# A change to a kernel

A Trainium2 kernel in raw Bass. Each change is traced through the code before it is run; then its result is given, and at the end why.

## The inputs

From the reference program:

~~~python
D_MODEL = 1024
BATCH = 1
SEQ = 256
DEPTH = 2
CTX_LEN = 256
GRID_W = 64
N_MIXERS = 2
N_HEADS = 8
HEAD_DIM = 64
V_DIM = 2 * HEAD_DIM
QK_WIDTH = N_HEADS * 2 * HEAD_DIM
V_WIDTH = N_HEADS * V_DIM
ROPE_THETA = 10000.0
ROPE_PAIRS = HEAD_DIM // 4
N_FOURIER_GROUPS = 4
FOURIER_GROUP = D_MODEL // N_FOURIER_GROUPS
D_FF = 2816
N_MOD = 9
Q_BLOCK = 128
EPS = 1e-6
N_ATTN_LAYERS = (DEPTH + N_MIXERS - 1) // N_MIXERS
N_FOURIER_LAYERS = DEPTH // N_MIXERS
DEPTH_2 = 1
CHUNK = 64
SB_BLOCK = 128
SB_HEADS = 8
SB_HEAD_DIM = 64
SB_WIDTH = SB_HEADS * SB_HEAD_DIM
RET_HEADS = 8
RET_QK_DIM = 64
RET_V_DIM = 128
RET_QK_WIDTH = RET_HEADS * RET_QK_DIM
RET_V_WIDTH = RET_HEADS * RET_V_DIM
IN_COLS = 3 * SB_WIDTH + 2 * RET_QK_WIDTH + 2 * RET_V_WIDTH
N_BRANCHES = 2
ROPE_BASE = 10000.0
N_GROUPS = 4
EXPERTS_PER_GROUP = 4
N_EXPERTS = N_GROUPS * EXPERTS_PER_GROUP
TOP_K_IN_GROUP = 2
D_FF_EXPERT = 512
_drawn_inputs = setup_inputs
def setup_inputs(seed=0):
    out = dict(first_inputs(seed))
    for name, value in second_inputs(seed + 1).items():
        if name != "x":
            out[name + "_2"] = value
    return out
def setup_inputs(seed=0):
    import zlib
    import numpy as np
    out = dict(_drawn_inputs(seed))
    spreads = {}
    factors = {'attn_q_g': 3.68,
     'attn_k_g': 4.026,
     'attn_lam_q1': 3.816,
     'attn_lam_k1': 5.071,
     'attn_lam_q2': 3.929,
     'attn_lam_k2': 8.0,
     'norm_mix_g_2': 2.679,
     'b_gate_2': 6.304,
     'ret_norm_g_2': 5.062,
     'norm_ffn_g_2': 3.184,
     'b_group_router_2': 4.149,
     'b_expert_router_2': 4.061,
     'norm_final_g_2': 2.841}
    for name, (base, spread) in spreads.items():
        noise = np.random.default_rng([zlib.crc32(name.encode()), seed]).standard_normal(out[name].shape)
        drawn = base * np.exp(spread * noise) if base else spread * noise
        out[name] = __import__('jax').numpy.asarray(drawn.astype(out[name].dtype))
    for name, factor in factors.items():
        out[name] = (out[name] * factor).astype(out[name].dtype)
    return out
~~~

## The kernel

This version passes the check below. Parts that the changes do not touch are left out, as marked.

~~~python
from contextlib import ExitStack
import numpy as np
import concourse.bass as bass
from concourse import mybir
F32 = mybir.dt.float32
F32R = mybir.dt.float32r
ALU = mybir.AluOpType
ACT = mybir.ActivationFunctionType
AX_X = mybir.AxisListType.X
P = 128
D = 1024
KD = D // P
SEQ = 256
CTX = 256
BOTH = SEQ + CTX
X_COLS = slice(CTX, BOTH)
# ... lines 17 to 26 left out
MOD_FIRST = 3 * D // MOD_W
# ... lines 28 to 99 left out
LINE = 64
TURN, PHASE = 256, 0
SKEW = TURN - LINE
NORM_W = BOTH + TURN // 4
H_COLS = slice(CTX - LINE // 4, BOTH - LINE // 4)
SHIFT_COLS = 2
X_SHIFT = slice(CTX, BOTH + SHIFT_COLS)
N_COLS_LATE = SEQ + SHIFT_COLS
# ... lines 108 to 145 left out
    before = (i[:, None] < i[None, :]).astype(np.float32)
# ... lines 147 to 203 left out
def stream():
    def ffn(name):
        for t, size in enumerate(THIRDS):
            yield f"{name}.up{t}", 2 * size // U, KD
            yield f"{name}.down{t}", KD // U, size
# ... lines 209 to 228 left out
def build(nc, t, out):
# ... lines 230 to 234 left out
    with ExitStack() as ctx:
# ... lines 236 to 252 left out
        xs = sb("xs", KD * BOTH)
# ... lines 254 to 256 left out
        nhi = sb("nhi", KD * NORM_W, F32R, at=nhi_at + SKEW)
        nlo = sb("nlo", KD * BOTH, F32R, at=nlo_at + SKEW)
# ... lines 259 to 270 left out
        modc = sb("modc", 3 * 72)
        acol = sb("acol", 3 * 24)
# ... lines 273 to 279 left out
        sq = sb("sq", 2 * BOTH)
# ... lines 281 to 284 left out
        rstd = sb("rstd", BOTH)
# ... lines 286 to 288 left out
        hf = sb("hf", 2 * BOTH)
        to_phase()
        region = place[0]
        hhi = sb("hhi", KD * BOTH, F32R)
        hlo = sb("hlo", KD * BOTH, F32R)
# ... lines 294 to 398 left out
        hhi_ready = sem("hhi_ready")
        hlo_ready = sem("hlo_ready")
# ... lines 401 to 414 left out
        f_ready = sem("f_ready")
        var_ready = sem("var_ready")
        rstd_ready = sem("rstd_ready")
        nt_ready = sem("nt_ready")
        nhi_ready = sem("nhi_ready")
        nlo_ready = sem("nlo_ready")
# ... lines 421 to 517 left out
        def col(name, k=0):
            at = VEC[name] + k
            return cols[:, at:at + 1]
# ... lines 521 to 536 left out
        def chunk(x, c, width=None, part=slice(0, BOTH)):
            width = width or (NORM_W if x is nhi else BOTH)
            w = (part.stop if part.stop is not None else width) - (part.start or 0)
            return x[:, bass.ds(c * width + (part.start or 0), w)]
# ... lines 541 to 566 left out
        def tok(T):
            return slice(BOTH - T, BOTH)
        def k128(w):
            return w.rearrange("(k p) n -> p k n", p=P)
        def run(eng, rounds, body, peel_first=False):
# ... lines 572 to 575 left out
            if rounds - 1 - first >= 2:
                with eng.Fori(first, rounds - 1) as i:
                    body(i, False)
            else:
                for i in range(first, rounds - 1):
                    body(i, False)
# ... lines 582 to 591 stand in the diff
        def spectrum(g, tc):
            return yt[:, (2 * g + tc) * SPEC_W:(2 * g + tc + 1) * SPEC_W]
        def edge_rows(x):
            return x[P - 1:P, :].rearrange("p (k n) -> p k n", k=KD)[:, FOURIER_GROUPS:, H_COLS]
        def frequencies(x, g):
            at = g * BOTH + H_COLS.start
            return x[:, at:at + SEQ + 1]
        def turned_tokens(x, g):
            at = g * BOTH + H_COLS.start
            return x[0:P - 1, at + SEQ:at:-1]
        def shift_column(rest):
            return nhi[:, :].rearrange("p (k n) -> p k n", k=KD)[:, :, BOTH + rest:BOTH + rest + 1]
        def shift_of(c, s):
            at = 72 * c + 24 * s
            return modc[:, at:at + KD].unsqueeze(2)
        S = {}
# ... lines 608 to 645 left out
        def _(sp):
# ... lines 647 to 707 left out
            def late_units(js):
                for j in js:
# ... lines 710 to 713 left out
                    l, m, dst, landed_, _ = row_unit(MOD_FIRST + j)
                    mod_unit(l, m, dst[:, :], landed_)
            def ffn(name, w_gu, w_d, mods=False, ahead=None):
                at = 0
                for th, size in enumerate(THIRDS):
                    if ahead:
                        ahead(th)
                    r0, rounds, _ = ph[f"{name}.up{th}"]
                    cuts = MOD_CUTS[th] if mods else (0, rounds)
                    for i0, i1 in zip(cuts, cuts[1:]):
                        if r0 + i0 == 0:
                            continue
                        def up(i):
                            for u in range(U):
                                slab(i + r0, u, KD, cols_of(w_gu, 2 * i + (at + u // 2 + (D_FF // P if u % 2 else 0))))
                                if mods:
                                    mod_load(i + r0, u, r0 + i0)
                                    if r0 + i0 == 1:
                                        gate_units(U + u)
                        if i1 - i0 > 1:
                            with sp.Fori(i0, i1) as i:
                                up(i)
                        else:
                            up(i0)
                    r0, rounds, _ = ph[f"{name}.down{th}"]
                    for i in range(rounds):
                        for u in range(U):
                            c = U * i + u
                            if mods and th == len(THIRDS) - 1:
                                late_units({KD - 2: (0, 1), KD - 1: (2, 3)}.get(c, ()))
                            slab(r0 + i, u, size, k128(w_d[at * P:(at + size) * P, :])[:, :, c * P:(c + 1) * P])
                            if mods:
                                mod_load(r0 + i, u, r0 + i)
                    at += size
            ffn("l0f1", t["ffn1_w_gu"][0], t["ffn1_w_d"][0], mods=True)
            def plain(name, w, c0, nk=KD, after=None):
                r0, rounds, _ = ph[name]
# ... lines 751 to 852 left out
        def _(act):
            link_at = [0]
            def link(ins):
                link_at[0] += 1
                ins.then_inc(act_link, 1)
                act.wait_ge(act_link, link_at[0])
            def split_hi(r, u, nk, wait_done=True):
# ... lines 860 to 862 left out
                nc.scalar.activation(hi[:, u * SLOT:u * SLOT + nk * P], raw[:, u * SLOT:u * SLOT + nk * P], ACT.Copy).then_inc(hi_ready, 1)
            def plain(name, side=None, squares=None, mods=None, late=None):
                r0, rounds, nk = ph[name]
                def body(i, last):
                    for u in range(U):
# ... lines 868 to 878 left out
                        if squares:
                            square(squares[0], squares[1], U * i + u, U * (r0 + i) + u + 1)
                        if late:
                            late_hi(late, U * i + u)
# ... lines 883 to 886 left out
                if side or squares or mods is not None:
# ... lines 888 to 891 left out
            def mod_scale(r, u, lowest):
# ... lines 893 to 895 left out
                for k in range(MOD_SCALED):
                    at = (u * KD + k) * MOD_W
                    ins = nc.scalar.activation(modw[:, at:at + MOD_W], modw[:, at:at + MOD_W], ACT.Copy, scale=csil[:, k:k + 1])
                ins.then_inc(mod_scaled, 1)
            def row_copy(batch):
                if FIRST_QUADS <= batch < LATE_ROWS:
                    act.wait_ge(mod_summed, min(ROW_BATCH * (batch - FIRST_QUADS + 1), QUADS))
                else:
                    act.wait_ge(mod_rows, batch + 1 if batch < FIRST_QUADS else FIRST_QUADS + batch - LATE_ROWS + 1)
# ... lines 905 to 916 stand in the diff
                if s == FOURIER_NORM:
                    nc.scalar.activation(xf[:, k * SEQ:(k + 1) * SEQ], chunk(xs, k, part=X_COLS), ACT.Copy, scale=gain(k)).then_inc(S["xf_ready"], 1)
                    return
                if k == 0 and set_ is not None:
                    nc.scalar.activation(shift_column(0), shift_of(*set_), ACT.Copy)
                nc.scalar.activation(chunk(nhi, k, part=X_COLS), chunk(xs, k, part=X_COLS), ACT.Copy, scale=gain(k)).then_inc(nhi_ready, 1)
            def hidden_pair_late(r, p, h, j, split0, split1):
                act.wait_ge(evacuated, U * r + 2 * p + 2)
                nc.scalar.activation(sg[:, p * BOTH:p * BOTH + SEQ], nt[:, p * BOTH:p * BOTH + SEQ], ACT.Silu, bias=bcol[:, 2 * p:2 * p + 1]).then_inc(sg_ready, 1)
                split0()
# ... lines 927 to 934 stand in the diff
                    def up(i, last):
                        n_k = next_nk(key) if last else nk
                        for p in range(2):
                            def split(u):
# ... lines 939 to 946 stand in the diff
                                    mod_scale(i + r0, 2, r0)
                                    split(3)
                                hidden_pair(i + r0, p, T, 2 * i + p, lambda: split_hi(i + (r0 + 1), 2, n_k), scale_and_split)
                            else:
# ... lines 951 to 962 stand in the diff
                          side=(lambda c: row_copy(BATCH_COPY_AT[U * ph[f"{name}.down{th}"][0] + c])
                                if U * ph[f"{name}.down{th}"][0] + c in BATCH_COPY_AT else None) if mods else None)
            def square(s, T, k, after):
                if after:
                    act.wait_ge(evacuated, after)
# ... lines 968 to 971 left out
                nc.scalar.activation(sq[:, (k % 2) * BOTH:(k % 2) * BOTH + T], chunk(xs, k, part=tok(T)), ACT.Square).then_inc(sq_ready, 1)
            def norm_root(s, T):
                act.wait_ge(var_ready, 2 * s + 2)
                nc.scalar.activation(rstd[:, 0:T], rv_[:, 0:T], ACT.Sqrt).then_inc(rstd_ready, 1)
            def norm_hi(s, T, shift, between=None):
                for k in range(KD):
                    if between:
                        between(k)
                    act.wait_ge(nt_ready, scaled_before(s) + k + 1)
                    src = nt[:, (k % 2) * BOTH:(k % 2) * BOTH + T]
                    halves = list(zip(shift(k), (T - SEQ, 0)))
                    for b, at in halves:
                        ins = nc.scalar.activation(chunk(wide_hi, k, part=slice(BOTH - T + at, BOTH - T + at + SEQ)), src[:, at:at + SEQ], ACT.Identity, bias=b)
                    ins.then_inc(nhi_ready, 1)
            def mod_shift(sets, s):
                return lambda k: [modc[:, 72 * c + 24 * s + k:72 * c + 24 * s + k + 1] for c in sets]
            def mod_late(s, c, part):
                return s, lambda k: acol[:, 24 * c + 8 * part + k:24 * c + 8 * part + k + 1], (c, part)
# ... lines 990 to 998 left out
            nc.scalar.activation(rstd[:, 0:4], rv_[:, 0:4], ACT.Sqrt).then_inc(rstd_ready, 1)
# ... lines 1000 to 1003 left out
            def first_hi(k):
# ... lines 1005 to 1007 left out
                for c in range(2):
                    at = CTX * (1 - c)
                    ins = nc.scalar.activation(chunk(wide_hi, k, part=slice(at, at + SEQ)), src[:, at:at + SEQ], ACT.Identity,
                                               bias=modc[:, 72 * c + k:72 * c + k + 1], scale=acol[:, 24 * c + k:24 * c + k + 1])
                ins.then_inc(nhi_ready, 1)
# ... lines 1013 to 1049 left out
            def q_root():
                act.wait_ge(S["qk_var"], 4)
                nc.scalar.activation(tq[:, BOTH:BOTH + 4 * HEADS], tr[:, BOTH:BOTH + 4 * HEADS], ACT.Sqrt, scale=1.0 / 64).then_inc(S["qk_rstd"], 1)
# ... lines 1053 to 1061 left out
            def keep_v(c, half):
# ... lines 1063 to 1067 left out
                nc.scalar.activation(dst, bank(half).rearrange("p (t n) -> p t n", t=2), ACT.Copy).then_inc(evacuated, 1)
# ... lines 1069 to 1072 left out
            def exps(n):
# ... lines 1074 to 1076 left out
                for c in range(2):
                    ti = 2 * (n % 2) + c
                    nc.scalar.activation(ee[:, ti * BOTH:(ti + 1) * BOTH], bank(4 + ti), ACT.Exp, bias=mx[:, ti:ti + 1],
                                         scale=q_scale(n)[:, c:c + 1], accum_out=rsum[:, ti:ti + 1]).then_inc(S["exp_done"], 1)
            def turned_copy(n):
# ... lines 1082 to 1086 left out
                nc.scalar.activation(dst, bank(weight_bank(n)).rearrange("p (k n) -> p k n", k=4), ACT.Copy).then_inc(S["at_copied"], 1)
# ... lines 1088 to 1094 left out
            def o_hi(h):
                act.wait_ge(S["on_turned"], h + 1)
                nc.scalar.activation(chunk(nhi, h, part=slice(0, SEQ)), bank(TURN_BANK[h % TILES], SEQ), ACT.Copy, scale=gqk[:, 0:1]).then_inc(S["on_hi"], 1)
# ... lines 1098 to 1123 left out
            o_root(1)
            o_hi(4)
            split_after(3, 0)
            o_hi(5)
            split_after(3, 1)
            o_hi(6)
# ... lines 1130 to 1138 stand in the diff
                act.wait_ge(S["y_done"], 2 * g + 1)
                nc.scalar.activation(spectrum(g, 0), bank(SPEC_BANK[g][0], SPEC_W), ACT.Copy, scale=rstd[:, 0:1]).then_inc(S["y_copied"], 1)
            def freq_hi(g, n):
                act.wait_ge(S["f_done"], n)
                nc.scalar.activation(frequencies(hhi, g), bank(FREQ_BANK[g], SEQ + 1), ACT.Copy).then_inc(S["f_hi"], 1)
                act.wait_ge(S["f_hi"], 2 * g + 1)
                nc.scalar.activation(chunk(hhi, FOURIER_GROUPS + g, part=H_COLS)[0:P - 1], turned_tokens(hhi, g), ACT.Copy).then_inc(S["f_hi"], 1)
            freq_hi(0, 1)
            freq_hi(1, 2)
            act.wait_ge(S["f_done"], 3)
            nc.scalar.activation(edge_hi[:, :], bank(EDGE_BANK, SEQ, 0, slice(0, FOURIER_GROUPS)), ACT.Copy).then_inc(S["y_copied"], 1)
            freq_hi(2, 4)
# ... lines 1151 to 1157 stand in the diff
                nc.scalar.activation(chunk(nhi, k, part=slice(0, SEQ)), nt[:, (k % 2) * BOTH:(k % 2) * BOTH + SEQ], ACT.Copy).then_inc(nhi_ready, 1)
            plain("sbq", side=lambda c: rows_hi(c - 1) if c else None)
            plain("sbk", side=lambda c: rows_hi(U + c - 1))
            rows_hi(KD - 1)
            def beside(T):
                for c in range(4):
                    if T == SBO_AT[c]:
                        act.wait_ge(S["sbo_done"], c + 1)
                        nc.scalar.activation(chunk(nhi, c, part=X_COLS), bank(6, SEQ), ACT.Copy).then_inc(S["sb_hi"], 1)
                for c in range(4):
                    if T == Z_AT[c]:
# ... lines 1169 to 1171 left out
                        link(nc.scalar.activation(wk3(0), two(4), ACT.Abs, scale=0.125))
                        link(nc.scalar.activation(wk(1), wk(0), ACT.Exp, scale=-1.0))
                        nc.scalar.activation(wk(0), wk(1), ACT.Ln, bias=const("ones", 1)).then_inc(S["sp_done"], 1)
# ... lines 1175 to 1187 left out
                if T == ROOT_AT + 1:
                    act.wait_ge(S["ro_var"], 2)
                    nc.scalar.activation(rstd[:, 0:SEQ], rv_[:, 0:SEQ], ACT.Sqrt).then_inc(S["ro_rstd"], 1)
# ... lines 1191 to 1199 left out
            def ret_hi(h):
                act.wait_ge(S["mix_full"], h + 1)
                nc.scalar.activation(chunk(nhi, h, part=X_COLS), yr[:, h * SEQ:(h + 1) * SEQ], ACT.Copy).then_inc(S["ro_hi"], 1)
# ... lines 1203 to 1206 left out
            def mix_hi(c):
                act.wait_ge(S["gate_raw"], c + 1)
                nc.scalar.activation(chunk(nhi, c, part=slice(0, SEQ)), gates[:, c * SEQ:(c + 1) * SEQ], ACT.Copy).then_inc(S["mix_hi"], 1)
# ... lines 1210 to 1212 left out
            for q in range(4):
# ... lines 1214 to 1217 left out
                nc.scalar.activation(token_pair(uhi, q), turned_pair(q), ACT.Copy).then_inc(S["xt_hi"], 1)
            act.wait_ge(var_ready, 15)
            nc.scalar.activation(tn("rstd", 2), tn("inv", 2), ACT.Sqrt).then_inc(rstd_ready, 1)
            for h in range(2):
                act.wait_ge(S["rt_max"], h + 1)
                nc.scalar.activation(tn("e", 8)[:, 4 * h:4 * h + 4], lg[:, 20 * h:20 * h + 4], ACT.Exp, bias=tn("negm", 2)[:, h:h + 1],
                                     accum_out=tn("sum", 2)[:, h:h + 1]).then_inc(S["rt_exp"], 1)
            def gather_hi(k, first):
# ... lines 1226 to 1229 left out
                nc.scalar.activation(xghi[:, at:at + SEQ], bank(4 + k % 4, SEQ), ACT.Copy, scale=col("norm_ffn", k)).then_inc(S["g_hi"], 1)
            def silu(t_, blocks, used):
                act.wait_ge(moe_used, used)
                for b in blocks:
# ... lines 1234 to 1237 left out
                    nc.scalar.activation(sg_of(b), gate_of(b), ACT.Silu, scale=wslot[:, 5 * b + 4:5 * b + 5]).then_inc(S["m_silu"], 1)
            def hidden_hi(t_, blocks):
                for b in blocks:
                    act.wait_ge(S["m_turned"], blocks_before(t_) + turn_order(t_).index(b) + 1)
                    nc.scalar.activation(mh_of(0, t_, b), turned_of(b), ACT.Copy).then_inc(S["mh_hi_done"], 1)
            def moe_split_hi(i):
# ... lines 1244 to 1249 left out
                nc.scalar.activation(ring(True, q), raw_slab(i), ACT.Copy).then_inc(moe_hi, 1)
            def y_hi(t_, b):
                act.wait_ge(moe_used, down_index(t_, DOWN_SLABS - 1, 0 if b in blocks_in(t_, 0) else 1) + 1)
                for n in range(2):
                    at = side(b) * D + n * 512
                    nc.scalar.activation(uhi[:, at:at + 512], bank(Y_BANK[b] + n), ACT.Copy).then_inc(S["yo_hi"], 1)
# ... lines 1256 to 1260 left out
            nc.scalar.activation(smat[:, :], ps[:, 4 * 512:4 * 512 + 5 * SEQ], ACT.Copy).then_inc(S["sm_done"], 1)
# ... lines 1262 to 1298 left out
            nc.scalar.activation(tn("rstd", 2), tn("inv", 2), ACT.Sqrt).then_inc(rstd_ready, 1)
        @block.vector
        def _(dve):
            link_at = [0]
            def link(ins):
                link_at[0] += 1
                ins.then_inc(dve_link, 1)
                dve.wait_ge(dve_link, link_at[0])
            v = nc.vector
            def split_lo(r, u, nk):
                dve.wait_ge(hi_ready, U * r + u + 1)
                s = slice(u * SLOT, u * SLOT + nk * P)
                v.tensor_tensor(lo[:, s], raw[:, s], hi[:, s].bitcast(F32), ALU.subtract).then_inc(lo_ready, 1)
            def add_square(s, T, k):
                dve.wait_ge(sq_ready, KD * (s - 1) + k + 1)
                acc, x = sqsum[:, 0:T], sq[:, (k % 2) * BOTH:(k % 2) * BOTH + T]
                if k == 1:
                    if s > 1:
                        dve.wait_ge(sq_summed, s - 1)
                    v.tensor_tensor(acc, sq[:, 0:T], x, ALU.add).then_inc(sq_used, 2)
                else:
                    dve.wait_ge(sq_used, (KD - 1) * (s - 1) + k)
                    v.tensor_tensor(acc, acc, x, ALU.add).then_inc(sq_used, 1)
# ... lines 1322 to 1345 left out
            def late_lo(late, k):
                s, gain, set_ = late
                dve.wait_ge(nhi_ready, splits_before(s) + k + 1)
                if k == 0 and set_ is not None:
                    v.tensor_tensor(shift_column(1), shift_of(*set_), shift_column(0).bitcast(F32), ALU.subtract)
                v.scalar_tensor_tensor(out=chunk(nlo, k, part=X_COLS), in0=chunk(xs, k, part=X_COLS), scalar=gain(k),
                                       in1=chunk(nhi, k, part=X_COLS).bitcast(F32), op0=ALU.mult, op1=ALU.subtract).then_inc(nlo_ready, 1)
# ... lines 1353 to 1356 left out
            def late_split(name):
                r0, rounds, _ = ph[name]
# ... lines 1359 to 1371 left out
            def mod_job(r, u):
# ... lines 1373 to 1375 left out
                if U * r < 2 * MOD_BOTH:
# ... lines 1377 to 1383 left out
                    for k in range(KD):
                        wk_ = modw[:, (2 * p * KD + k) * MOD_W:(2 * p * KD + k + 1) * MOD_W]
                        for cond in range(2):
# ... lines 1387 to 1389 left out
                            else:
                                dve.wait_ge(mod_link, base + 2 * k + (cond - 1))
                                ins = v.scalar_tensor_tensor(out=a, in0=wk_, scalar=c, in1=a, op0=ALU.mult, op1=ALU.add)
# ... lines 1393 to 1400 left out
                for k in range(rest):
                    wk_ = w[:, (MOD_SCALED + k) * MOD_W:(MOD_SCALED + k + 1) * MOD_W]
                    v.scalar_tensor_tensor(out=wk_, in0=wk_, scalar=csil[:, MOD_SCALED + k:MOD_SCALED + k + 1], in1=w[:, k * MOD_W:(k + 1) * MOD_W],
                                           op0=ALU.mult, op1=ALU.add).then_inc(mod_link, 1)
                dve.wait_ge(mod_link, rest * job + (rest + 2 * MOD_BOTH * (KD - 1 - rest)))
# ... lines 1406 to 1412 stand in the diff
                    dve.wait_ge(hlo_ready, h - 1)
                dve.wait_ge(sg_ready, h + 1)
# ... lines 1415 to 1423 stand in the diff
                dve.wait_ge(slab_done, U * r + 2 * p + 2)
# ... lines 1425 to 1442 stand in the diff
                    def up(i, last):
                        n_k = next_nk(key) if last else nk
                        for p in range(2):
                            def split(u):
# ... lines 1447 to 1454 stand in the diff
                                    mod_job(i + r0, 2)
                                    split(3)
# ... lines 1457 to 1473 stand in the diff
                    take_mod(XC, 0, 24, 40)
                    dve.wait_ge(mod_copied, 6)
                    take_mod(((0, 0),), 0, 40, 72)
                    dve.wait_ge(mod_copied, 7)
                if c == 3:
# ... lines 1479 to 1483 left out
            def add_to_x(T, gate):
                def evac(u, c):
                    g = gate(c)
                    for i, (col_, at) in enumerate(zip(g, (T - SEQ, 0))):
                        x = chunk(xs, c, part=slice(BOTH - T + at, BOTH - T + at + SEQ))
                        ins = v.scalar_tensor_tensor(out=x, in0=bank(u, SEQ, at), scalar=col_, in1=x, op0=ALU.mult, op1=ALU.add)
                    ins.then_inc(evacuated, 1)
                return evac
            def gates_of(sets, s):
                return lambda c: [gcol[:, bass.ds(24 * k + 8 * s + c, 1)] for k in sets]
            def norm_var(s, T, sums=None):
                dve.wait_ge(sq_summed, s)
                v.tensor_scalar(rs[:, 0:T], bank(4, T) if sums is None else sums, 1.0 / D, EPS, ALU.mult, ALU.add).then_inc(var_ready, 1)
                dve.wait_ge(var_ready, 2 * s + 1)
                v.reciprocal(rv_[:, 0:T], rs[:, 0:T]).then_inc(var_ready, 1)
            def norm_apply(s, T, gain, shift, root):
                def lo_of(k):
                    dve.wait_ge(nhi_ready, splits_before(s) + k + 1)
# ... lines 1502 to 1506 left out
                    ins.then_inc(nlo_ready, 1)
                for k in range(KD):
                    if k >= 2:
                        dve.wait_ge(nlo_ready, splits_before(s) + k - 1)
# ... lines 1511 to 1514 left out
                    ins.then_inc(nt_ready, 1)
# ... lines 1516 to 1518 left out
            def mod_late(s, c, part):
                return s, lambda k: acol[:, 24 * c + 8 * part + k:24 * c + 8 * part + k + 1], (c, part)
# ... lines 1521 to 1563 left out
            v.tensor_scalar(rs[:, 4:8], rs[:, 0:4], 1.0 / D, EPS, ALU.mult, ALU.add).then_inc(var_ready, 1)
# ... lines 1565 to 1567 left out
            for i in range(4):
                v.tensor_scalar(sqsum[:, i * P:(i + 1) * P], const("ident"), rstd[:, i:i + 1], None, ALU.mult).then_inc(x_made, 1)
# ... lines 1570 to 1667 left out
            def q_inverse():
                x = slice(BOTH, BOTH + 4 * HEADS)
                dve.wait_ge(S["qk_summed"], K_BATCHES + HEADS)
                v.tensor_scalar(tq[:, x], bank(4, 4 * HEADS), 1.0 / 64, EPS, ALU.mult, ALU.add).then_inc(S["qk_var"], 1)
                dve.wait_ge(S["qk_var"], 3)
                v.reciprocal(tr[:, x], tq[:, x]).then_inc(S["qk_var"], 1)
            def qk_rope(h):
# ... lines 1675 to 1685 left out
                v.tensor_tensor(qx, nt[:, 0:512].rearrange("p (a n) -> p a n", a=2), nt[:, 512:1024].rearrange("p (a n) -> p a n", a=2), ALU.add).then_inc(S["qk_roped"], 1)
# ... lines 1687 to 1698 left out
            def k_head(h):
# ... lines 1700 to 1705 left out
                v.scalar_tensor_tensor(out=kc, in0=kc, scalar=col("k_g"), in1=bank(b, SEQ), op0=ALU.mult, op1=ALU.mult).then_inc(S["qk_done"], 1)
# ... lines 1707 to 1721 left out
            def weights(n):
# ... lines 1723 to 1729 left out
                v.scalar_tensor_tensor(out=e0, in0=e1, scalar=rsum2[:, 2 * q + 1:2 * q + 2], in1=e0, op0=ALU.mult, op1=ALU.add).then_inc(S["a_done"], 1)
# ... lines 1731 to 1733 left out
            def o_inverse(i):
                dve.wait_ge(S["on_sq"], (EARLY_UNITS, UNITS)[i])
                v.tensor_scalar(unit_sums(1, i), unit_sums(0, i), 1.0 / P, EPS, ALU.mult, ALU.add).then_inc(S["on_var"], 1)
# ... lines 1737 to 1742 left out
            def o_lo(h):
                dve.wait_ge(S["on_hi"], h + 1)
                v.scalar_tensor_tensor(out=chunk(nlo, h, part=slice(0, SEQ)), in0=bank(TURN_BANK[h % TILES], SEQ), scalar=gqk[:, 0:1],
                                       in1=chunk(nhi, h, part=slice(0, SEQ)).bitcast(F32), op0=ALU.mult, op1=ALU.subtract).then_inc(S["on_lo"], 1)
# ... lines 1747 to 1778 left out
            split_after(3, 0)
            o_lo(5)
            o_diag(7)
            split_after(3, 1)
            o_lo(6)
            o_lo(7)
# ... lines 1785 to 1795 stand in the diff
                dve.wait_ge(S["y_done"], 2 * g + 2)
                v.tensor_scalar(spectrum(g, 1), bank(SPEC_BANK[g][1], SPEC_W), rstd[:, 1:2], None, ALU.mult).then_inc(S["f_lo"], 1)
                if g == 1:
                    late_split("l1f1.down2")
            def freq_lo(g):
                dve.wait_ge(S["f_hi"], 2 * g + 1)
                v.tensor_tensor(frequencies(hlo, g), bank(FREQ_BANK[g], SEQ + 1), frequencies(hhi, g).bitcast(F32), ALU.subtract).then_inc(S["f_lo"], 1)
                dve.wait_ge(S["f_lo"], FOURIER_GROUPS + 2 * g + 1)
                v.tensor_copy(chunk(hlo, FOURIER_GROUPS + g, part=H_COLS)[0:P - 1], turned_tokens(hlo, g)).then_inc(S["f_lo"], 1)
            freq_lo(0)
            freq_lo(1)
            dve.wait_ge(S["y_copied"], FOURIER_GROUPS + 1)
            v.tensor_tensor(edge_lo[:, :], bank(EDGE_BANK, SEQ, 0, slice(0, FOURIER_GROUPS)), edge_hi[:, :].bitcast(F32), ALU.subtract).then_inc(S["y_copied"], 1)
            freq_lo(2)
            freq_lo(3)
            plain("fourier", add_to_x(SEQ, gates_of((2,), 1)), squares=(5, SEQ), late=mod_late(5, 2, 2))
# ... lines 1812 to 1818 stand in the diff
                dve.wait_ge(nhi_ready, splits_before(7) + k + 1)
                v.tensor_tensor(chunk(nlo, k, part=slice(0, SEQ)), nt[:, (k % 2) * BOTH:(k % 2) * BOTH + SEQ],
                                chunk(nhi, k, part=slice(0, SEQ)).bitcast(F32), ALU.subtract).then_inc(nlo_ready, 1)
            def rows_norm(k):
                if k >= 2:
                    dve.wait_ge(nlo_ready, splits_before(7) + k - 1)
                v.scalar_tensor_tensor(out=nt[:, (k % 2) * BOTH:(k % 2) * BOTH + SEQ], in0=chunk(xs, k, part=X_COLS), scalar=col("norm_mix", k),
                                       in1=rstd[:, 0:SEQ], op0=ALU.mult, op1=ALU.mult).then_inc(nt_ready, 1)
                if k:
                    rows_lo(k - 1)
            def scaled_chunks_of(x):
                def evac(u, c):
                    v.tensor_tensor(x[:, c * SEQ:(c + 1) * SEQ], bank(u, SEQ), rstd[:, 0:SEQ], ALU.mult).then_inc(evacuated, 1)
# ... lines 1832 to 1839 left out
            def gate_in(u, c):
                v.tensor_scalar(gates[:, bass.ds(c * SEQ, SEQ)], bank(u, SEQ), cols[:, bass.ds(c + VEC["b_gate"], 1)], None, ALU.add).then_inc(evacuated, 1)
# ... lines 1842 to 1845 left out
            def beside(T):
                for c in range(4):
                    if T == SBO_LO_AT[c]:
                        dve.wait_ge(S["sb_hi"], c + 1)
                        v.tensor_tensor(chunk(nlo, c, part=X_COLS), bank(6, SEQ), chunk(nhi, c, part=X_COLS).bitcast(F32), ALU.subtract).then_inc(S["sb_lo"], 1)
                for c in range(4):
# ... lines 1852 to 1857 left out
                    if T == SUM_AT[c]:
                        dve.wait_ge(S["suf_done"], c + 1)
                        v.tensor_tensor(wk3(1), wk3(2), two(6), ALU.subtract).then_inc(S["arg_done"], 1)
# ... lines 1861 to 1863 left out
                if T in ROT_AT:
                    j = ROT_AT.index(T)
                    for i, x in enumerate((rq, rk)):
# ... lines 1867 to 1873 left out
                        v.tensor_tensor(x, nt[:, 0:SEQ], nt[:, SEQ:2 * SEQ], ALU.add).then_inc(S["rot_done"], 1)
# ... lines 1875 to 1885 left out
                if T == ROOT_AT:
                    dve.wait_ge(S["ro_ss"], 1)
                    v.tensor_scalar(nt[:, 0:SEQ], bank(6, SEQ), 1.0 / P, EPS, ALU.mult, ALU.add).then_inc(S["ro_var"], 1)
# ... lines 1889 to 1898 left out
            def ret_scale(h):
                y = yr[:, h * SEQ:(h + 1) * SEQ]
                dve.wait_ge(S["ro_spread"], h + 1)
                v.scalar_tensor_tensor(out=y, in0=y, scalar=col("ret_norm", h), in1=bank(4 + h % 4, SEQ), op0=ALU.mult, op1=ALU.mult).then_inc(S["ro_scaled"], 1)
# ... lines 1903 to 1907 left out
            def ret_lo(h):
                dve.wait_ge(S["ro_hi"], h + 1)
                v.tensor_tensor(chunk(nlo, h, part=X_COLS), yr[:, h * SEQ:(h + 1) * SEQ], chunk(nhi, h, part=X_COLS).bitcast(F32), ALU.subtract).then_inc(S["ro_lo"], 1)
            def gated(first):
                def evac(u, c):
                    g = gates[:, (first + c) * SEQ:(first + c + 1) * SEQ]
                    dve.wait_ge(S["gate_done"], (first + c) // 2 + 1)
                    v.tensor_tensor(g, bank(u, SEQ), g, ALU.mult).then_inc(evacuated, 1)
                return evac
# ... lines 1917 to 1974 left out
                link(v.scalar_tensor_tensor(out=l3[:, h], in0=bank(6 + h, 20), scalar=tn("rstd", 2)[:, h:h + 1], in1=rbias[:, :], op0=ALU.mult, op1=ALU.add))
# ... lines 1976 to 2044 left out
            v.tensor_copy(w5[:, :, 4:5], tn2("rstd", 1))
# ... lines 2046 to 2119 left out
                v.scalar_tensor_tensor(out=out_t[:, h * D:(h + 1) * D], in0=x_tok[:, h * D:(h + 1) * D], scalar=tn("rstd", 2)[:, h:h + 1],
                                       in1=gfin[:, :], op0=ALU.mult, op1=ALU.mult).then_inc(S["fin_out"], 1)
        @block.tensor
        def _(pe):
# ... lines 2124 to 2157 left out
            def rows_pairs(name, T, side=None):
                r0, rounds, _ = ph[name]
# ... lines 2160 to 2203 left out
            def unit_rows(m):
# ... lines 2205 to 2207 left out
                _, _, w, landed_, at = row_unit(m)
# ... lines 2209 to 2229 left out
            def turn(batch):
# ... lines 2231 to 2235 left out
                for b in range(2):
                    if not rows:
                        l, m, _, _, _ = row_unit(batch_units(batch)[0])
# ... lines 2239 to 2255 left out
                if idx == LAST_QUAD_AT:
                    job_rows(QUADS - 1)
            h_at = [0]
            def ffn(name, T, norm, mods=False, squares=None):
                n_up, part_up = (N_COLS_LATE, X_SHIFT) if T == SEQ else (T, tok(T))
                xh, xl = (nhi, nlo) if T == SEQ else (wide_hi, wide_lo)
# ... lines 2262 to 2267 stand in the diff
                                if u == 0:
                                    first_pair(r0, nk, n_up, xh, xl, part_up, late(norm))
                            else:
                                slab(i + r0, u, nk, n_up, xh, xl, part_up)
                            if mods:
                                row_steps(U * (r0 + i) + u)
                    if mods:
                        for i in range(1 if th == 0 else 0, rounds):
                            up(i)
                    elif th == 0:
                        up(0, True)
                        rounds_of(1, rounds, up)
                    else:
                        rounds_of(0, rounds, up)
                    r0, rounds, nk = ph[f"{name}.down{th}"]
                    for i in range(rounds):
                        for u in range(U):
                            c = U * i + u
                            if c < 2:
                                if c == 0:
                                    first_pair(r0, nk, T, hhi, hlo, part_down, lambda k: pe.wait_ge(hlo_ready, h_at[0] + k + 1))
                            else:
                                slab(r0 + i, u, nk, T, hhi, hlo, part_down)
                            if mods:
                                row_steps(U * (r0 + i) + u)
                    h_at[0] += size
                if squares:
                    norm_sum(*squares)
            def norm_sum(s, T):
# ... lines 2297 to 2300 left out
                pe.matmul(bank(4, T), const("ones"), sq[:, last:last + T], start=False, stop=True).then_inc(sq_summed, 1)
            def normed(s):
                return lambda k: pe.wait_ge(nlo_ready, splits_before(s) + k + 1)
            def late(s):
                def chunk_ready(k):
                    if k == 4:
                        norm_sum(s, SEQ)
                    pe.wait_ge(nlo_ready, splits_before(s) + k + 1)
# ... lines 2309 to 2338 left out
            def normalised(k):
                pe.wait_ge(nlo_ready, k + 1)
# ... lines 2341 to 2941 left out
~~~

## The check

Each version is built for the chip and then run in the instruction-level simulator with its race detector on. The run must end, and the outputs must be finite and agree with the reference within bounds. A version can fail by a data race, a semaphore race, a deadlock, NaN or inf, wrong values, a read of memory that it has not written, or a refusal by the build. The simulator fills memory that was never written with NaN and refuses most reads of bytes that still belong to an earlier tile. The race detector takes semaphore waits and drains, with what follows from them, as order. Queue order serves between TensorE's matmuls and transposes, except in the row-tile case below; on another engine it does not order a compute instruction's write after an earlier compute instruction's read, whatever the distance. It also counts as data races, when nothing orders them, two engines on one PSUM bank and 32-partition quadrant, reads included; two matmuls from different row tiles of one tiling mode into one bank and quadrant; and two Pool instructions in which different Q7 cores both read or both write the same 16 partitions, the cores being counted from each operand's start partition. A wait on an engine's compute instruction covers its earlier compute instructions. Most reads of SBUF or PSUM bytes last written under another tensor's name are refused, padding included.

## Change 1, to the kernel above

~~~diff
--- before.py
+++ after.py
@@ -582,10 +582,21 @@
             body(rounds - 1, True)
         FOURIER_NORM = 4
         LATE_HIDDEN = sum(THIRDS)
+        FINISHED = (2, 3, 5)
+        FIN_COLS = slice(0, SEQ)
         def splits_before(s):
-            return KD * (s - (1 if s > FOURIER_NORM else 0))
+            return KD * (s - (1 if s > FOURIER_NORM else 0) + sum(1 for f in FINISHED if f < s))
+        def finished_before(s):
+            return splits_before(s) + KD
         def scaled_before(s):
-            return KD * {0: 0, 1: 1, 6: 2}[s]
+            return KD * {0: 0, 1: 1, 2: 2, 3: 3, 5: 4, 6: 5}[s]
+        def fin_raw(k):
+            return sq[:, (k % 2) * BOTH:(k % 2) * BOTH + SEQ]
+        def fin_rest(k):
+            return sq[:, (k % 2) * BOTH + SEQ:(k % 2 + 1) * BOTH]
+        def fin_columns(s, k):
+            c, part = {2: (0, 2), 3: (2, 0), 5: (2, 2)}[s]
+            return acol[:, 24 * c + 8 * part + k:24 * c + 8 * part + k + 1], modc[:, 72 * c + 24 * part + k:72 * c + 24 * part + k + 1]
         SPEC_BANK = ((5, 6), (7, 4), (0, 1), (2, 3))
         FREQ_BANK = (5, 6, 7, 4)
         EDGE_BANK = 3
@@ -905,12 +916,12 @@
                 if batch >= 2:
                     act.wait_ge(mod_first_done, batch - 1)
                 nc.scalar.activation(row_buffer(batch), bank(BATCH_BANK[batch], MOD_W), ACT.Copy).then_inc(mod_rows_copied, 1)
-            def hidden_pair(r, p, T, j, split0, split1):
+            def hidden_pair(r, p, T, j, split0, split1, part=None):
                 act.wait_ge(slab_done, U * r + 2 * p + 2)
                 nc.scalar.activation(sg[:, p * BOTH:p * BOTH + T], bank(2 * p, T), ACT.Silu).then_inc(sg_ready, 1)
                 split0()
                 act.wait_ge(evacuated, U * r + 2 * p + 2)
-                nc.scalar.activation(chunk(hhi, j, part=tok(T)), hf[:, p * BOTH:p * BOTH + T], ACT.Copy).then_inc(hhi_ready, 1)
+                nc.scalar.activation(chunk(hhi, j, part=part or tok(T)), hf[:, p * BOTH:p * BOTH + T], ACT.Copy).then_inc(hhi_ready, 1)
                 split1()
             def late_hi(late, k):
                 s, gain, set_ = late
@@ -927,8 +938,14 @@
                 act.wait_ge(f_ready, h + 1)
                 nc.scalar.activation(chunk(hhi, j, part=H_COLS), hf[:, p * BOTH:p * BOTH + SEQ], ACT.Copy).then_inc(hhi_ready, 1)
                 split1()
+            def finish_hi(s, k):
+                gain, shift = fin_columns(s, k)
+                act.wait_ge(nt_ready, scaled_before(s) + k + 1)
+                out = chunk(nhi, k, part=FIN_COLS)
+                link(nc.scalar.activation(out, fin_raw(k), ACT.Identity, scale=gain, bias=shift))
+                nc.scalar.activation(fin_rest(k), out.bitcast(F32), ACT.Identity, scale=-1.0, bias=shift).then_inc(nhi_ready, 1)
             h_at = [0]
-            def ffn(name, T, squares=None, mods=False, late=None):
+            def ffn(name, T, squares=None, mods=False, late=None, norm=None):
                 for th, size in enumerate(THIRDS):
                     key = f"{name}.up{th}"
                     r0, rounds, nk = ph[key]
@@ -939,8 +956,13 @@
                                 split_hi(i + (r0 + 1), u, n_k)
                                 if mods:
                                     mod_scale(i + r0, u, r0)
+                            if T == SEQ and th == 0:
+                                hidden_pair_late(i + r0, p, 2 * i + (h_at[0] + p), 2 * i + p, lambda: split(2 * p), lambda: split(2 * p + 1))
+                                if 2 * i + p:
+                                    finish_hi(norm, 2 * i + p - 1)
+                                continue
                             if T == SEQ:
-                                hidden_pair_late(i + r0, p, 2 * i + (h_at[0] + p), 2 * i + p, lambda: split(2 * p), lambda: split(2 * p + 1))
+                                hidden_pair(i + r0, p, T, 2 * i + p, lambda: split(2 * p), lambda: split(2 * p + 1), H_COLS)
                                 continue
                             if mods and last and p and th == len(THIRDS) - 1:
                                 def scale_and_split():
@@ -951,12 +973,13 @@
                                 hidden_pair(i + r0, p, T, 2 * i + p, lambda: split(2 * p), lambda: split(2 * p + 1))
                             if mods and U * (r0 + i) + 2 * p + 1 in BATCH_COPY_AT:
                                 row_copy(BATCH_COPY_AT[U * (r0 + i) + 2 * p + 1])
-                    if mods:
+                    if mods or T == SEQ and th == 0:
                         for i in range(rounds):
                             up(i, i == rounds - 1)
                     else:
                         run(act, rounds, up)
-                    if T == SEQ:
+                    if T == SEQ and th == 0:
+                        finish_hi(norm, KD - 1)
                         h_at[0] += size
                     plain(f"{name}.down{th}", squares=squares if th == len(THIRDS) - 1 else None,
                           mods=0 if mods and th < len(THIRDS) - 1 else None, late=late if th == len(THIRDS) - 1 else None,
@@ -1130,9 +1153,9 @@
             o_hi(7)
             plain("wo", squares=(2, SEQ), late=mod_late(2, 0, 2))
             norm_root(2, SEQ)
-            ffn("l0f2", SEQ, squares=(3, SEQ), late=mod_late(3, 2, 0))
+            ffn("l0f2", SEQ, squares=(3, SEQ), late=mod_late(3, 2, 0), norm=2)
             norm_root(3, SEQ)
-            ffn("l1f1", SEQ, squares=(4, SEQ), late=mod_late(FOURIER_NORM, 2, 1))
+            ffn("l1f1", SEQ, squares=(4, SEQ), late=mod_late(FOURIER_NORM, 2, 1), norm=3)
             norm_root(FOURIER_NORM, 2)
             act.wait_ge(rstd_ready, FOURIER_NORM + 1)
             for g in range(FOURIER_GROUPS):
@@ -1151,7 +1174,7 @@
             freq_hi(3, 5)
             plain("fourier", squares=(5, SEQ), late=mod_late(5, 2, 2))
             norm_root(5, SEQ)
-            ffn("l1f2", SEQ, squares=(6, SEQ), late=(6, lambda k: col("norm_mix", k), None))
+            ffn("l1f2", SEQ, squares=(6, SEQ), late=(6, lambda k: col("norm_mix", k), None), norm=5)
             norm_root(6, SEQ)
             def rows_hi(k):
                 act.wait_ge(nt_ready, scaled_before(6) + k + 1)
@@ -1406,7 +1429,7 @@
                 if u == 0:
                     dve.wait_ge(mod_summed, r - 1)
                 v.reduce_sum(acc(u), w[:, rest * MOD_W:].rearrange("p (k n) -> p n k", n=MOD_W), AX_X).then_inc(mod_jobs, 1)
-            def hidden_pair(r, p, T, h, j, split0, split1):
+            def hidden_pair(r, p, T, h, j, split0, split1, part=None):
                 f = hf[:, p * BOTH:p * BOTH + T]
                 up = bank(2 * p + 1, T)
                 if not (isinstance(h, int) and h < 2):
@@ -1415,9 +1438,18 @@
                 v.tensor_tensor(f, sg[:, p * BOTH:p * BOTH + T], up, ALU.mult).then_inc(evacuated, 2)
                 split0()
                 dve.wait_ge(hhi_ready, h + 1)
-                v.tensor_tensor(chunk(hlo, j, part=tok(T)), f, chunk(hhi, j, part=tok(T)).bitcast(F32), ALU.subtract).then_inc(hlo_ready, 1)
+                v.tensor_tensor(chunk(hlo, j, part=part or tok(T)), f, chunk(hhi, j, part=part or tok(T)).bitcast(F32), ALU.subtract).then_inc(hlo_ready, 1)
                 split1()
-            def hidden_pair_late(r, p, h, j, split0, split1):
+            def finish_raw(s, k):
+                if k >= 2:
+                    dve.wait_ge(nlo_ready, finished_before(s) + k - 1)
+                v.tensor_tensor(fin_raw(k), chunk(xs, k, part=X_COLS), rstd[:, 0:SEQ], ALU.mult).then_inc(nt_ready, 1)
+            def finish_lo(s, k):
+                gain, _ = fin_columns(s, k)
+                dve.wait_ge(nhi_ready, finished_before(s) + k + 1)
+                v.scalar_tensor_tensor(out=chunk(nlo, k, part=FIN_COLS), in0=fin_raw(k), scalar=gain, in1=fin_rest(k),
+                                       op0=ALU.mult, op1=ALU.add).then_inc(nlo_ready, 1)
+            def hidden_pair_late(r, p, h, late_h, j, split0, split1, scaled, gated):
                 x2 = nt[:, p * BOTH:(p + 1) * BOTH]
                 f = hf[:, p * BOTH:p * BOTH + SEQ]
                 pair = ps[:, 2 * p * 512:2 * (p + 1) * 512].rearrange("p (b n) -> p b n", b=2)
@@ -1425,18 +1457,21 @@
                 v.reduce_sum(bcol[:, 2 * p:2 * p + 2], pair[:, :, SEQ:SEQ + SHIFT_COLS], AX_X)
                 v.tensor_tensor(x2.rearrange("p (b n) -> p b n", b=2), pair[:, :, 0:SEQ], rstd[:, 0:SEQ].unsqueeze(1).to_broadcast([P, 2, SEQ]),
                                 ALU.mult).then_inc(evacuated, 2)
+                scaled()
                 dve.wait_ge(hlo_ready, h - 1)
                 dve.wait_ge(evacuated, U * r + 2 * p + 2)
                 dve.wait_ge(sg_ready, h + 1)
                 v.scalar_tensor_tensor(out=f, in0=x2[:, SEQ:2 * SEQ], scalar=bcol[:, 2 * p + 1:2 * p + 2], in1=sg[:, p * BOTH:p * BOTH + SEQ],
                                        op0=ALU.add, op1=ALU.mult).then_inc(f_ready, 1)
+                gated()
                 split0()
                 dve.wait_ge(hhi_ready, h + 1)
-                dve.wait_ge(f_ready, h + (1 - LATE_HIDDEN))
+                dve.wait_ge(f_ready, late_h + 1)
                 v.tensor_tensor(chunk(hlo, j, part=H_COLS), f, chunk(hhi, j, part=H_COLS).bitcast(F32), ALU.subtract).then_inc(hlo_ready, 1)
                 split1()
             h_at = [0]
-            def ffn(name, T, gate, squares, mods=False, late=None):
+            late_at = [0]
+            def ffn(name, T, gate, squares, mods=False, late=None, norm=None):
                 for th, size in enumerate(THIRDS):
                     key = f"{name}.up{th}"
                     r0, rounds, nk = ph[key]
@@ -1447,8 +1482,14 @@
                                 split_lo(i + (r0 + 1), u, n_k)
                                 if mods:
                                     mod_job(i + r0, u)
+                            if T == SEQ and th == 0:
+                                j = 2 * i + p
+                                hidden_pair_late(i + r0, p, h_at[0] + j, late_at[0] + j, j, lambda: split(2 * p), lambda: split(2 * p + 1),
+                                                 lambda: finish_raw(norm, j - 1) if j else None,
+                                                 lambda: finish_lo(norm, j - 2) if j >= 2 else None)
+                                continue
                             if T == SEQ:
-                                hidden_pair_late(i + r0, p, 2 * i + (h_at[0] + p), 2 * i + p, lambda: split(2 * p), lambda: split(2 * p + 1))
+                                hidden_pair(i + r0, p, T, 2 * i + (h_at[0] + p), 2 * i + p, lambda: split(2 * p), lambda: split(2 * p + 1), H_COLS)
                                 continue
                             if mods and last and p and th == len(THIRDS) - 1:
                                 def job_and_split():
@@ -1457,17 +1498,21 @@
                                 hidden_pair(i + r0, p, T, 2 * i + (h_at[0] + p), 2 * i + p, lambda: split_lo(i + (r0 + 1), 2, n_k), job_and_split)
                             else:
                                 hidden_pair(i + r0, p, T, 2 * i + (h_at[0] + p), 2 * i + p, lambda: split(2 * p), lambda: split(2 * p + 1))
-                    if mods:
+                    if mods or T == SEQ and th == 0:
                         for i in range(rounds):
                             up(i, i == rounds - 1)
                     else:
                         run(dve, rounds, up)
                     h_at[0] += size
+                    if T == SEQ and th == 0:
+                        late_at[0] += size
+                        finish_raw(norm, KD - 1)
+                        finish_lo(norm, KD - 2)
                     if mods and th == 0:
                         first_gates()
                     plain(f"{name}.down{th}", add_to_x(T, gate), mods=0 if mods and th < len(THIRDS) - 1 else None,
                           squares=(squares, T) if th == len(THIRDS) - 1 else None, late=late if th == len(THIRDS) - 1 else None,
-                          side=layer_columns if mods and th == 1 else None)
+                          side=layer_columns if mods and th == 1 else (lambda c: finish_lo(norm, KD - 1) if c == 0 else None) if T == SEQ and th == 0 else None)
             def layer_columns(c):
                 if c == 2:
                     dve.wait_ge(mod_first_done, 7)
@@ -1785,11 +1830,11 @@
             plain("wo", add_to_x(SEQ, gates_of((0,), 1)), squares=(2, SEQ), late=mod_late(2, 0, 2))
             late_norm(mod_late(2, 0, 2), "wo")
             dve.wait_ge(rstd_ready, 3)
-            ffn("l0f2", SEQ, gates_of((0,), 2), 3, late=mod_late(3, 2, 0))
+            ffn("l0f2", SEQ, gates_of((0,), 2), 3, late=mod_late(3, 2, 0), norm=2)
             late_norm(mod_late(3, 2, 0), "l0f2.down2")
             dve.wait_ge(rstd_ready, 4)
             v.tensor_scalar(shift16[:, :].rearrange("p (k n) -> p k n", k=KD), modc[:, 168:168 + KD].unsqueeze(2).to_broadcast([P, KD, 2]), 16.0, None, ALU.mult)
-            ffn("l1f1", SEQ, gates_of((2,), 0), 4)
+            ffn("l1f1", SEQ, gates_of((2,), 0), 4, norm=3)
             norm_var(FOURIER_NORM, 2, bank(4, 2, 510))
             dve.wait_ge(rstd_ready, FOURIER_NORM + 1)
             for g in range(FOURIER_GROUPS):
@@ -1812,7 +1857,7 @@
             late_norm(mod_late(5, 2, 2), "fourier")
             dve.wait_ge(rstd_ready, 6)
             mix_late = (6, lambda k: col("norm_mix", k), None)
-            ffn("l1f2", SEQ, gates_of((2,), 2), 6, late=mix_late)
+            ffn("l1f2", SEQ, gates_of((2,), 2), 6, late=mix_late, norm=5)
             late_norm(mix_late, "l1f2.down2")
             dve.wait_ge(rstd_ready, 7)
             def rows_lo(k):
@@ -2262,6 +2307,9 @@
                 part_down = H_COLS if T == SEQ else tok(T)
                 for th, size in enumerate(THIRDS):
                     r0, rounds, nk = ph[f"{name}.up{th}"]
+                    if T == SEQ and th == 1:
+                        n_up, part_up = SEQ, FIN_COLS
+                        pe.wait_ge(nlo_ready, finished_before(norm) + KD)
                     def up(i, first=False):
                         for u in range(U):
                             if first and u < 2:
~~~

### Trace

1. Hunks in order.
   - Helpers: `FINISHED`, `FIN_COLS = slice(0, SEQ)`, new counts in `splits_before`/`scaled_before`, and `fin_raw`/`fin_rest` in `sq`.
   - ACT: `hidden_pair` gains `part`; `finish_hi` is new (reads `sq`; writes `nhi`, `sq`); third 0 of SEQ ffns is unrolled; thirds 1 and 2 use `hidden_pair` with `H_COLS`. Calls pass `norm=2, 3, 5`.
   - DVE: `finish_raw`, `finish_lo` are new; `hidden_pair_late` gets `late_h`, `scaled`, `gated`; `late_at` is new; `side` on down0 does the last `finish_lo`.
   - PE: at third 1, `n_up, part_up = SEQ, FIN_COLS`, with a wait on `nlo_ready`.

2. Counts of `nhi_ready`/`nlo_ready`. Producers in order: norms 0, 1, 2, finish 2, 3, finish 3, 5, finish 5, 6, rows 7, eight each. By formula: `splits_before(3)` = 8·(3+1) = 32, the true total. s=5: 8·(4+2) = 48, true. s=6: 8·(5+3) = 64, true. s=7: 8·(6+3) = 72, true. `finished_before(2)` = 16+8 = 24, true. `nt_ready`: 0, 8, then finishes at 16, 24, 32, rows at 40. This matches the five entries of `scaled_before`.

3. Which third sizes does the schedule need? Pairs j run 0..size−1. Raw calls cover 0..size−2 and then `KD - 1`, so size must be 8. THIRDS stands in left-out lines. The 22 blocks must split into even sizes, at most 8 if a slab slot holds KD blocks, so some order of 8, 8, 6. The printed lines do not fix the order; 8 first is taken.

4. Can the finish chain wait on itself?
   - j=0: no finish calls.
   - j=1: DVE runs raw 0 after incrementing `evacuated`; ACT ends the pair with `finish_hi(0)`, which waits for `nt_ready` 17 at s=2.
   - j=2: DVE raw 1, then `finish_lo(0)`, waiting for `nhi_ready` 25. ACT set that at the end of pair 1, and nothing there needs DVE's pair 2.
   - j=3: raw 2 waits for `nlo_ready` 24+1, from lo 0.
   - j=7: raw 6 waits for 29, from lo 4, done in pair 6; then lo 5.
   - After the loop: raw 7 waits for 30 (lo 5); lo 6 waits for hi 6, issued at the end of ACT's pair 7; ACT's hi 7 needs raw 7.
   - Down0, c=0: lo 7 waits for hi 7, which ACT issues before its down0.

   Every wait points backwards. Down has KD//U = 2 rounds, so if DVE's `plain` goes through `run`, i stays a Python int and `c == 0` is decided properly; that body is left out.

5. Is `sq` reused too early? Raw k takes columns (k%2)·512 to +256 and rest the next 256; the last is 768..1024 of 1024.
   - Before raw 1 overwrites slot 1, `norm_sum` must have read it: `dve.wait_ge(sq_summed, s)` in `norm_var` precedes the rstd. That also covers DVE's own `add_square` reads, since the sum follows them.
   - Raw k over raw k−2: `dve.wait_ge(nlo_ready, finished_before(s) + k - 1)` covers DVE's read, and through `nhi_ready` ACT's.
   - ACT's rest k over rest k−2 follows `nt_ready` k+1, which follows lo k−2.
   - `square` in down2 waits for an evacuation that DVE issues after lo 7.

   All reuse is ordered.

6. Same-engine reads. DVE lo k reads the raw k that DVE wrote: `nhi_ready` follows `nt_ready`, so it is ordered. ACT reads back `nhi`: the first activation is wrapped in `link`, whose wait follows. `link_at` is a Python counter and would miscount in a Fori; third 0 is unrolled on ACT, so it is exact.

7. Does down0 overwrite `xs` before raw reads it? A DVE write after a DVE read needs more than queue order. Lo 0..6 have waited for `nhi_ready`, hence for `nt_ready` of raw 0..6, before down0. Chunk 7 is rewritten at c=7, and lo 7 at c=0 waits for raw 7's chain. Closed whichever side of evacuation 0 the call has.

8. `nhi`/`nlo` columns 0..256. Previous readers are `wo` matmuls (s=2), then up2 of the previous ffn. Both writers have since waited through `slab_done` or `evacuated` of later slabs. During up0 PE reads `nhi` 256..514 of a 576-wide chunk, disjoint from 0..256. For `nlo`, 512 wide, a literal 258-column read would enter the next chunk, and for k=7 leave the tensor. The passing kernel therefore cannot read that width, though the slab lines are left out. For up1, `pe.wait_ge(nlo_ready, finished_before(norm) + KD)` awaits lo 7, and that covers the his. Names written and read are the same `nhi` and `nlo`.

9. Values. hi = round(gain·raw + shift); rest = −hi + shift; lo = gain·raw + rest = gain·raw + shift − hi. This is the split of the normed x. Columns: s=2 gives c=0, part 2; s=3 gives 2, 0; s=5 gives 2, 2, equal to the `mod_late` triples and to `shift_of`. Thirds 1 and 2 now need no rstd or shift, and `hidden_pair` applies none. All eight chunks are taken before down0 changes them.

10. Thirds 1 and 2. ACT waits for `slab_done` 2p+2 and reads bank 2p while DVE reads bank 2p+1. `sg_ready`, `hhi_ready` and `hlo_ready` still rise once per pair, and DVE's `h_at` grows by size in every third. `f_ready` now rises only in third 0: ACT's `h_at` and DVE's `late_at` both grow only there, giving 0, 8, 16. `hf` reuse waits for `hlo_ready` h−1, covering pair h−2 in the same slot. For `sg`, a slot is rewritten only after PE's next slab, which needs the earlier evacuation, or the earlier `hlo` at the late boundary. `part or tok(T)` gives `H_COLS`, matching `part_down`.

11. Operand legality. ACT Identity with [P,1] scale and bias appears already in `first_hi`. DVE's `scalar_tensor_tensor` takes two SBUF inputs starting at partition 0, so the different-quadrant hazard in the Trainium skill's VectorE page does not arise.

12. Weighing. The riskiest new access is the `sq` ping-pong shared by DVE and ACT; the `nlo_ready` wait in `finish_raw` closes it. The `xs` rewrite is closed by the waits of lo 0..6 and of lo 7. What stays open are unseen lines: the third order, and anything aliasing the left `nhi` columns. No printed line leads to a fault, so a pass is forecast.

Verdict before the run: it passes the check (chance of passing: 77 in 100).

### Result

The version passed the check. It also gave the right result on a Trainium2 chip.

## Why change 1 passed

A near version failed with a data race:

~~~text
RaceCondition: Single-core race (core 0)
WRITE(sq_70) without proper synchronization with prior op READ(sq_70) which is DVE instruction #835, but this WRITE is only synchronized with DVE instructions through #834.
[cut]
~~~

From that version to this one:

~~~diff
--- before.py
+++ after.py
@@ -1442,4 +1442,6 @@
                 split1()
             def finish_raw(s, k):
+                if k >= 2:
+                    dve.wait_ge(nlo_ready, finished_before(s) + k - 1)
                 v.tensor_tensor(fin_raw(k), chunk(xs, k, part=X_COLS), rstd[:, 0:SEQ], ALU.mult).then_inc(nt_ready, 1)
             def finish_lo(s, k):
~~~

The easiest place to break was `sq`, used two chunks deep. `finish_raw(s, k)` on DVE writes `fin_raw(k)`, the columns that `finish_lo(s, k - 2)`, also on DVE, read one pair earlier. By the check's stated rule, DVE queue order does not order a write after an earlier read. The line that does is `dve.wait_ge(nlo_ready, finished_before(s) + k - 1)`: for s=2, k=2 it asks for 25, the increment of lo 0.

The near version lacked only that wait. Its message names a write to `sq` unsynchronised with DVE read #835 and covered through #834. In a pair, the `scalar_tensor_tensor` that increments `f_ready` comes directly before `gated()`. The later `dve.wait_ge(f_ready, late_h + 1)` covers that instruction but not the `finish_lo` behind it. So #834 is likely that instruction and #835 likely `finish_lo`; the message names neither.

ACT's `fin_rest(k)` write is ordered after DVE's read of `fin_rest(k - 2)`, because ACT waits for `nt_ready` of raw k. ACT's read of raw k-2 is covered through `nhi_ready`, for which lo k-2 waited. The counts agree: 24 before the first finish, then 32, 48, 64 and 72 for `splits_before` of 3, 5, 6 and 7.

The trace in hindsight. Step 5 decided it, naming the `nlo_ready` wait whose absence the near version's race exposes. One count is false: step 2 speaks of the five entries of `scaled_before`, but the diff prints six (keys 0, 1, 2, 3, 5 and 6); the six values that the step lists are right. Recounted: `finished_before(2)` is 24, raw 2 waits for 25, raw 6 for 29, raw 7 for 30, and `nt_ready` bases are 16, 24, 32 and 40. Step 3 took 8 as the first third, since `THIRDS` is left out. Step 8 inferred the width read from `nlo` without the slab lines. Step 4 rested on the unprinted body of `plain`. The simulator pass removes the doubt about a fault there in that model, and the chip run gave a right result too, though neither prints those lines.

To carry over. When a change adds a two-slot buffer written and read by the same VectorE queue, find for each rewrite a semaphore wait that covers the read two chunks back, and check that existing waits do not stop one instruction short of it.
